# A change to a kernel

A Trainium2 kernel in raw Bass. Each change is traced through the code before it is run; then its result is given, and at the end why.

## The inputs

From the reference program:

~~~python
D_MODEL = 1024
BATCH = 1
SEQ = 512
DEPTH = 2
GRID_W = 64
NUM_MIXERS = 2
HEAD_DIM = 64
MIX_WIDTH = D_MODEL
A_HEADS = MIX_WIDTH // HEAD_DIM
A_WIN_ROWS = 8
A_WIN_COLS = 16
B_Q_HEADS = MIX_WIDTH // HEAD_DIM
B_KV_HEADS = 4
B_QBLK = 128
ROPE_THETA = 10000.0
ROPE_SECTION = HEAD_DIM // 2
PLE_DIM = 256
NORM_EPS = 1e-6
DEPTH_2 = 1
NSA_HEADS = 8
NSA_KV = 2
NSA_REP = NSA_HEADS // NSA_KV
RWKV_HEADS = 8
NSA_WIDTH = NSA_HEADS * HEAD_DIM
RWKV_WIDTH = RWKV_HEADS * HEAD_DIM
MIX_WIDTH_2 = NSA_WIDTH + RWKV_WIDTH
KV_WIDTH = NSA_KV * HEAD_DIM
ROPE_DIM = HEAD_DIM // 4
ROPE_THETA_2 = 500000.0
CMP_BLOCK = 32
CMP_STRIDE = 16
CMP_HIDDEN = 256
SEL_BLOCK = 64
SEL_TOPK = 8
WINDOW = 512
Q_BLOCK = 128
DECAY_RANK = 64
ICLR_RANK = 64
RWKV_SHIFT_WIDTH = 3 * RWKV_WIDTH + DECAY_RANK + ICLR_RANK
IN_SIZES = (NSA_WIDTH, KV_WIDTH, KV_WIDTH, KV_WIDTH, KV_WIDTH, KV_WIDTH, KV_WIDTH,
            3 * NSA_HEADS, NSA_WIDTH, RWKV_SHIFT_WIDTH, RWKV_WIDTH)
RMS_EPS = 1e-6
def setup_inputs(seed=0):
    out = dict(first_inputs(seed))
    for name, value in second_inputs(seed + 1).items():
        if name != "x":
            out[name + "_2"] = value
    return out
def setup_inputs(seed=0):
    import zlib
    import numpy as np
    out = dict(_drawn_inputs(seed))
    spreads = {}
    factors = {'norm_g': 5.456,
     'a_rpb': 6.865,
     'b_q_norm': 8.0,
     'b_k_norm': 8.0,
     'ple_norm_g': 12.869,
     'cmp_pos_k_2': 8.0,
     'cmp_w1_k_2': 3.064,
     'cmp_w2_k_2': 2.768,
     'cmp_pos_v_2': 5.071,
     'decay_up_2': 8.0,
     'k_k_2': 21.249,
     'gn_w_2': 2.815,
     'gn_b_2': 7.459}
    for name, (base, spread) in spreads.items():
        noise = np.random.default_rng([zlib.crc32(name.encode()), seed]).standard_normal(out[name].shape)
        drawn = base * np.exp(spread * noise) if base else spread * noise
        out[name] = __import__('jax').numpy.asarray(drawn.astype(out[name].dtype))
    for name, factor in factors.items():
        out[name] = (out[name] * factor).astype(out[name].dtype)
    return out
~~~

## The kernel

This version passes the check below. Parts that the changes do not touch are left out, as marked.

~~~python
import math
from contextlib import ExitStack
import numpy as np
import concourse.bass as bass
from concourse import mybir
F32 = mybir.dt.float32
F32R = mybir.dt.float32r
BF16 = mybir.dt.bfloat16
I32 = mybir.dt.int32
ALU = mybir.AluOpType
ACT = mybir.ActivationFunctionType
X = mybir.AxisListType.X
# ... lines 13 to 77 left out
def program(nc, A, out):
    ctx = ExitStack()
    with ctx:
# ... lines 81 to 103 left out
        arena = sb2("arena", [P, NARENA], (0, 12288), (16384, 9728))
# ... lines 105 to 231 left out
        def S(name):
            if name not in made:
                made[name] = sem(name)
            return made[name]
# ... lines 236 to 411 left out
        def _(pe):
# ... lines 413 to 1093 left out
            def state_step(i, c):
                k = 2 * i + c
                evacuated(pe, ("rm", i, c))
                pe.wait_ge(S("R_state"), k + 1)
                b = begin(("St", k), "v")
                for h in range(8):
                    e, j = 64 * (h % 2), h // 2
                    ins = mm(b[e:e + 64, j * 64:j * 64 + 64], MT[e:e + 64, c, j, :],
                             Sst[e:e + 64, k % 4, j * 64:j * 64 + 64], True, True)
                end(ins)
# ... lines 1104 to 1154 left out
            def spread_job(i):
                pe.wait_ge(S("R_gx"), i + 1)
                b = begin(("gb", i), "v")
                for j in range(4):
                    ins = nc.tensor.transpose(b[:, j * P:(j + 1) * P], bxg[:, j * P:(j + 1) * P], ident)
                end(ins)
# ... lines 1161 to 1169 left out
                product(("D4", i), "a", heads_a2, heads_d2, ("D2", "A2"))
                product(("A4", i), "a", heads_d2, heads_a2)
            def second_q(i):
                pe.wait_ge(S("R_q1"), i + 1)
                pe.wait_ge(S("R_plus"), 3 * i + 1)
                product(("Q2", i), "a", heads_i, heads_qa)
            def third_q(i):
                pe.wait_ge(S("R_plus"), 3 * i + 2)
                product(("Q3", i), "a", heads_j, heads_qb, ("Q2",))
            def far(i):
                product(("KT", i), "a", heads_e, heads_a2, ("QT",))
                product(("K", i), "a", heads_a2, heads_e)
            def far_q(i):
                product(("K2", i), "v", heads_a, heads_d, ("K",))
                pe.wait_ge(S("R_plus"), 3 * i + 3)
                product(("Q5", i), "a", heads_i, heads_qb)
            grams(0)
            token_major(0, (3, 2))
            out_part(0, 0, 0, 3)
            pe.wait_ge(S("R_rk"), 4)
            bonus_sums(0)
            bonus_sums(1)
            squares_of_near(0)
            values(0)
            bonus_sums(2)
            bonus_sums(3)
            out_part(0, 0, 0, 1)
            fourths(0)
            second_q(0)
            out_part(0, 1, 0, 1)
            product(("D8", 0), "v", heads_a, heads_d, ("A4",))
            out_part(0, 1, 0, 1)
            third_q(0)
            out_part(0, 1, 0, 1)
            product(("Q4", 0), "a", heads_d2, heads_qa, ("D8", "Q3"))
            out_part(0, 1, 0, 1)
            turned(0)
            out_part(0, 0, 1, 1)
            far(0)
            out_part(0, 0, 1, 2)
            far_q(0)
            token_major(0, (0, 1))
            out_part(0, 0, 1, 1)
            product(("RR", 0), "a", heads_d2, heads_qa, ("K2", "Q5"))
            for i in range(1, NT):
                p = i - 1
                early, late = beside[i]
                grams(i)
                solved(p)
                out_part(*early, 2)
                state_maps(p)
                state_adds(p)
                own_outputs(p)
                token_major(i, (3, 2))
                out_part(*early, 1)
                state_step(p, 0)
                squares_of_near(i)
                values(i)
                if p:
                    spread_job(p - 1)
                out_part(*early, 1)
                state_step(p, 1)
                fourths(i)
                second_q(i)
                out_part(*late, 1)
                product(("D8", i), "v", heads_a, heads_d, ("A4",))
                state_outputs(p)
                third_q(i)
                out_part(*late, 1)
                product(("Q4", i), "a", heads_d2, heads_qa, ("D8", "Q3"))
                mean_job(p)
                turned(i)
                out_part(*late, 1)
                far(i)
                out_part(*late, 1)
                far_q(i)
                square_job(p)
                token_major(i, (0, 1))
                product(("RR", i), "a", heads_d2, heads_qa, ("K2", "Q5"))
            cycle.append(NBANK - 1)
# ... lines 1250 to 1264 stand in the diff
            out_part(1, 1, 1, 2, hold=None)
            square_job(p)
            out_part(1, 0, 2, hold=None)
            spread_job(p)
            out_part(1, 1, 2, hold=None)
            for n in range(2):
                out_part(1, n, 3, hold=None)
        @block.scalar
        def _(act):
            xin = A["x"][0].rearrange("(r c) d -> c r d", r=GR)
            act.dma_start(x[:, 0, :], xin[0:CT]).then_inc(s_x[0], 16)
            act.wait_ge(S("vrow_zero"), 1)
            c = 0
            for src, n in rows:
                act.dma_start(vrow[c:c + n, :], src).then_inc(s_vrow, 16)
                c += n
            act.dma_start(x[:, 3, :], xin[3 * CT:]).then_inc(s_x[3], 16)
            def copy(o, i, scale=1.0):
                return nc.scalar.activation(o, i, ACT.Copy, scale=scale)
            nsq = [0]
            def square(tag, i, col, junk=junk, x=x):
                if nsq[0]:
                    act.wait_ge(S("squares_done"), nsq[0])
                nsq[0] += 1
                nc.scalar.activation(junk, x[:, i, :], ACT.Square, accum_out=stat[:, col + i:col + i + 1])\
                  .then_inc(S("squares_done"), 1)
                act.wait_ge(S("squares_done"), nsq[0])
                act.sem_inc(S("ss_" + tag), 1)
            def squares(tag, ready, col):
                for i in range(NT):
                    ready(i)
                    square(tag, i, col)
            split = [0]
            def high(upto):
                while split[0] < len(splits) and splits[split[0]] <= upto:
                    n = splits[split[0]]
                    raw_here(act, n)
                    if split[0] in (4, 5):
                        act.wait_ge(filled, J[("A", SEVEN[-1], ("6", "11")[split[0] - 4])] + 1)
                    elif split[0] >= NHI:
                        act.wait_ge(filled, half_last[splits[split[0] - NHI]] + 1)
                    m = halves[n][1][0] * halves[n][1][1]
                    nc.scalar.activation(rounded(high_slot(n)[:, 0:m]), raw_slot(n)[:, 0:m], ACT.Copy).then_inc(s_whi, 1)
                    split[0] += 1
            def high_half(tag, i, hf):
                evacuated(act, (tag, i, hf))
                nc.scalar.activation(rounded(tile_of(hTf, tag, i, hf)), tile_of(full[tag], tag, i, hf), ACT.Copy)\
                  .then_inc(S("hi_" + tag), 1)
            def high_tile(tag, i):
                for hf in range(2):
                    high_half(tag, i, hf)
            def head(tag, first, drain):
                high_tile(tag, 1)
                drain(0)
                high_tile(tag, 2)
                high(first + 1)
                drain(1)
                high_tile(tag, 3)
                drain(2)
                drain(3)
            def high_pair(j):
                nc.scalar.activation(rounded(o_high[:, T * j:T * j + T]), hT[:, j, :], ACT.Copy)\
                    .then_inc(S("o_high"), 1)
            def loaded(i):
                act.wait_ge(s_x[i], 16)
            for i in range(3):
                loaded(i)
                square("norm0", i, 0)
            key = "vec"
            b = take(act, key)
            give(copy(vec[:, :], b[:, 0:P]), key)
            high_tile("norm0", 0)
            high(0)
            loaded(3)
            square("norm0", 3, 0)
            def drain_v(n, i):
                key = ("Av", n, i)
                b = take(act, key)
                give(copy(va[:, i, 256 * (n - 8):256 * (n - 7)], b[:, 0:256]), key)
            high_tile("norm0", 1)
# ... lines 1345 to 1736 left out
            for i in range(NT + 1):
                p = i - 1
                if i:
# ... lines 1740 to 1743 left out
                    for c in range(2):
                        key = ("Bm", p, c)
                        b = take(act, key)
                        if p:
                            act.wait_ge(S("R_state"), 2 * p + 1)
# ... lines 1749 to 1798 left out
        def _(dve):
# ... lines 1800 to 2434 left out
            nc.vector.memset(Sst[:, 0, :], 0.0).then_inc(S("R_state"), 1)
# ... lines 2436 to 2464 left out
            def finish(i):
                key = ("gb", i)
                b = take(dve, key)
                y = yF[:, :, i * P:(i + 1) * P]
                give(TT(y, y, j4(b[:, :]), ALU.mult), key)
                evacuated(dve, key)
                dve.wait_ge(S("R_bonus"), i + 1)
                for j in range(4):
                    ts = slice(i * P, (i + 1) * P)
                    STT(yF[:, j, ts], yF[:, j, ts], vcol("gnw", j), rF[:, j, ts], ALU.mult, ALU.add)\
                        .then_inc(S("R_y"), 1)
            def gate(i):
                dve.wait_ge(S("R_y"), 4 * i + 4)
                ts = slice(i * P, (i + 1) * P)
                STT(mixB[:, :, ts], yF[:, :, ts], 0.5, Gr[:, :, ts], ALU.mult, ALU.mult).then_inc(S("R_done"), 1)
            def masks(i):
                for jj in range(2):
                    for e in range(2):
                        key = ("gr", i, jj, e)
                        h0 = 4 * jj + e
                        b = take(dve, key)
                        TT(ap(AE[:, h0, :], [(256, 2), (CH, 2), (1, CH)]), ap(b[:, :], [(256, 2), (0, 2), (1, CH)]),
                           ap(C("a16e16"), [(0, 2), (CH, 2), (1, CH)]), ALU.mult).then_inc(S("R_gram"), 1)
                        give(TT(ap(BX[:, i % 2, h0, 1, :], [(512, 2), (1, 3 * CH)]), ap(b[:, :], [(256, 2), (1, 3 * CH)], CH),
                                ap(C("gram"), [(0, 2), (1, 3 * CH)]), ALU.mult), key)
                for e in range(2):
                    key = ("gd", i, e)
                    b = take(dve, key)
                    if e:
                        TT(mAo, b[:, 256:512].rearrange("p (j t) -> p j t", j=4),
                           ap(C("a16e16"), [(0, 4), (1, CH)]), ALU.mult)
                    give(TT(ap(mD[:, e, :], [(2 * CH, 4), (1, CH)]), b[:, 0:256].rearrange("p (j t) -> p j t", j=4),
                            ap(C("a16t"), [(0, 4), (1, CH)]), ALU.mult), key)
            def maps(i):
                for c in range(2):
                    key = ("rm", i, c)
                    b = take(dve, key)
                    b = b[:, :].rearrange("p (j n) -> p j n", j=4)
                    TT(MT[:, c, :, :], b[:, :, 0:CH], ap(C("ident64"), [(0, 4), (1, CH)]), ALU.add)
                    give(TT(RHO[:, :, CH * c:CH * c + CH], b[:, :, CH:P], AR[:, :, i, 1, CH * c:CH * c + CH], ALU.add), key)
            def state(i, c):
                k = 2 * i + c
                key = ("St", k)
                b = take(dve, key)
                evacuated(dve, ("Bm", i, c))
                nx = Sst[:, (k + 1) % 4, :]
                give(TT(nx, b[:, 0:256], Bm[:, c, :], ALU.add), key)
                evacuated(dve, key)
                nv = nx.rearrange("p (j v) -> p j v", j=4)
                TT(nv, nv, ap(PC[:, :, k], [(8, 4), (0, 64)]), ALU.mult).then_inc(S("R_state"), 1)
            def outputs(i):
                key = ("Y2", i)
                b = take(dve, key)
                evacuated(dve, ("Y1", i, 1))
                yi = yF[:, :, i * P:(i + 1) * P]
                give(TT(yi, yi, b[:, :].rearrange("p (j t) -> p j t", j=4), ALU.add), key)
                evacuated(dve, key)
            def out_roots(i):
                v, y = stat[:, 24 + i:26 + i], stat[:, 32 + i:34 + i]
                link(TS(v, v, 1.0 / D, EPS, ALU.mult, ALU.add))
                rsqrt(y, v, stat[:, 36:38])
            def norm_out(i, a=0, b=D):
                STT(x_out[:, i, a:b], x_out[:, i, a:b], stat[:, 32 + i:33 + i], gb2[:, a:b], ALU.mult, ALU.mult)\
                    .then_inc(S("out_ready"), 1)
            masks(0)
            gateC(3, "R_tanh", Gr)
            dve.wait_ge(S("R_mix"), 13)
            for j in range(4):
                key = ("bb", j)
                b = take(dve, key)
                give(STT(rF[:, j, :], b[:, :], float(HD), vF[:, j, :], ALU.mult, ALU.mult), key)
            add_half(0, 0, 0)
            plus_one(("D8", 0), mD2)
            add_half(0, 1, 0)
            plus_one(("K2", 0), mD2)
            add_half(0, 0, 1)
            for i in range(1, NT):
                p = i - 1
                early, late = beside[i]
                masks(i)
                maps(p)
                state(p, 0)
                if p:
                    finish(p - 1)
                add_half(*early)
                state(p, 1)
                if p:
                    gate(p - 1)
                plus_one(("D8", i), mD2)
                outputs(p)
                centre(p)
                add_half(*late)
# ... lines 2557 to 2568 stand in the diff
            add_half(1, 1, 1)
            spread_of(p)
            add_half(1, 0, 2)
            finish(p)
            gate(p)
            add_half(1, 1, 2)
            dve.wait_ge(S("ss_out"), 2)
            out_roots(0)
            dve.wait_ge(s_gb[1], 16)
            norm_out(0)
            add_half(1, 0, 3)
            norm_out(1)
            add_half(1, 1, 3)
            dve.wait_ge(S("ss_out"), 3)
            TT(x_out[:, 2, :], x_out[:, 2, :], gb2[:, :], ALU.mult).then_inc(S("out_gained"), 1)
            dve.wait_ge(S("ss_out"), 5)
            link(TT(stat[:, 27:28], stat[:, 27:28], stat[:, 28:29], ALU.add))
            out_roots(2)
            dve.sem_inc(S("out_roots"), 1)
            norm_out(3, 0, 512)
            norm_out(3, 512, D)
        @block.gpsimd
        def _(pool):
            pool.dma_start(cst[:, 0:P], A["cst"][:, 0:P]).then_inc(s_ident, 16)
            pool.dma_start(rpb_in[0:16, 0:465], A["a_rpb"][0].rearrange("h a b -> h (a b)")).then_inc(s_rpb, 16)
            pool.wait_ge(s_rpbr, 2)
            pool.dma_start(scratch, rrev).then_inc(s_scr, 16)
            def load_bias(h):
                src = bass.AP(scratch.tensor, h * 1024 + 49, [[1, 16], [64, 8], [1, 512]])
                pool.dma_start(ext[:, h % 2, :], src).then_inc(s_ext[h % 2], 16)
            def lower(n0, n1=None):
                for n in range(n0, (n0 if n1 is None else n1) + 1):
                    if n in splits:
                        pool.wait_ge(s_whi, splits.index(n) + 1)
                        m = halves[n][1][0] * halves[n][1][1]
                        for o in range(0, m, m // 4):
                            r = raw_slot(n)[:, o:o + m // 4]
                            nc.gpsimd.tensor_tensor(rounded(r), r, read_back(high_slot(n)[:, o:o + m // 4]), ALU.subtract)\
                                .then_inc(s_wlo, 1)
            def low_half(tag, i, hf, n):
                pool.wait_ge(S("hi_" + tag), n)
                v = tile_of(low[tag], tag, i, hf)
                nc.gpsimd.tensor_tensor(rounded(v), tile_of(full[tag], tag, i, hf), read_back(tile_of(hTf, tag, i, hf)),
                                        ALU.subtract).then_inc(S("lo_" + tag), 1)
            def low_tiles(tag):
                for i in range(3):
                    for hf in range(2):
                        low_half(tag, i, hf, 2 * i + hf + 1)
            def low_pair(l, j):
                pool.wait_ge(S("o_high"), 8 * l + j + 1)
                nc.gpsimd.tensor_tensor(rounded(hT[:, j, :]), hT[:, j, :], read_back(o_high[:, T * j:T * j + T]), ALU.subtract)\
                    .then_inc(S("o_low"), 1)
            def low_embedding(l):
                pool.wait_ge(S("pw_high"), l + 1)
                nc.gpsimd.tensor_tensor(rounded(pw_lo), pw_lo, read_back(pw_hi), ALU.subtract).then_inc(S("pw_low"), 1)
            for hf in range(2):
                low_half("norm0", 0, hf, hf + 1)
            lower(0)
            for i in range(1, NT):
                for hf in range(2):
                    low_half("norm0", i, hf, 2 * i + hf + 1)
            for l in range(NT):
                pool.wait_ge(s_x[l], 16)
            pool.dma_start(cst[:, P:], A["cst"][:, P:]).then_inc(s_cst, 16)
            lower(1)
            pool.dma_start(w2[:, 0, :, :], A["cmp_w2_k_2"][0].rearrange("(b p) d -> p b d", p=P)).then_inc(s_small, 16)
            pool.dma_start(w2[:, 1, :, :], A["cmp_w2_v_2"][0].rearrange("(b p) d -> p b d", p=P)).then_inc(s_small, 16)
            pool.wait_ge(S("squares_done"), NT)
            for i in range(4):
                nc.gpsimd.memset(bias[i][0:64, 256:384], NEG).then_inc(S("bias_edge"), 1)
            pool.wait_ge(s_scr, 16)
            load_bias(0)
            load_bias(1)
            lower(2, 3)
            pool.wait_ge(s_cst, 16)
            mask = C("nbr")
            for h in range(16):
                if h in (2, 4):
                    for m in range(4) if h == 2 else range(4, 7 * len(SEVEN)):
                        if m % 7 not in (4, 5):
# ... lines 2649 to 2797 left out
~~~

## The check

Each version is built for the chip and then run in the instruction-level simulator with its race detector on. The run must end, and the outputs must be finite and agree with the reference within bounds. A version can fail by a data race, a semaphore race, a deadlock, NaN or inf, wrong values, a read of memory that it has not written, or a refusal by the build. The simulator fills memory that was never written with NaN and refuses most reads of bytes that still belong to an earlier tile.

## Change 1, to the kernel above

~~~diff
--- before.py
+++ after.py
@@ -1250,15 +1250,15 @@
             p = NT - 1
             solved(p)
             out_part(1, 1, 0, 2, hold=None)
-            spread_job(p - 1)
             state_maps(p)
             state_adds(p)
             own_outputs(p)
             out_part(1, 1, 0, 2, hold=None)
             state_step(p, 0)
             out_part(1, 0, 1, 2, hold=None)
-            state_step(p, 1)
+            spread_job(p - 1)
             out_part(1, 0, 1, 2, hold=None)
+            pe.wait_ge(S("R_state"), 2 * p + 2)
             state_outputs(p)
             out_part(1, 1, 1, 2, hold=None)
             mean_job(p)
@@ -2557,12 +2557,11 @@
                 plus_one(("K2", i), mD2)
                 spread_of(p)
             p = NT - 1
-            finish(p - 1)
-            gate(p - 1)
             maps(p)
             add_half(1, 1, 0)
             state(p, 0)
-            state(p, 1)
+            finish(p - 1)
+            gate(p - 1)
             add_half(1, 0, 1)
             outputs(p)
             centre(p)
~~~

### Trace

1. Hunk 1 (PE tail, `p = 3`): `spread_job(2)` moves from before `state_maps(3)` to after the first half of `out_part(1, 0, 1, ...)`. `state_step(3, 1)`, the producer of PSUM key `("St", 7)`, disappears. `pe.wait_ge(S("R_state"), 8)` is added before `state_outputs(3)`. Hunk 2 (DVE tail): `finish(2)` and `gate(2)` move after `state(3, 0)`, and `state(3, 1)` disappears. This touches `Sst`, `Bm`, `PC`, `yF`, `rF`, `mixB`, `R_state`, `R_y` and `R_done`.

2. R_state arithmetic. The memset gives 1, and each `state(i, c)` adds 1 through its final TT. `state(0,0)` gives 2, `state(1,1)` (k=3) gives 5, and `state(3,0)` (k=6) gives 8. Nothing now produces 9. The new wait needs `2*3+2 = 8`, which is reached. On the scalar side, `act.wait_ge(S("R_state"), 2 * p + 1)` at p=3 needs 7, already given by k=5. No printed wait needs 9. Some regions that might hold one are left out, and no printed line implies such a wait.

3. Is the dropped state needed? `state(3,1)` wrote `Sst[:, 8 % 4 = 0, :]`, the state after the last chunk. Chunks 6 and 7 start from slots 2 and 3. Slot 3 is written by `state(3,0)` as `(6+1) % 4`. The only printed consumer that would take slot 0 next is a step for k=8, which does not exist. The body of `state_outputs` is left out; its added guard of 8 matches a read of slots 2 and 3. The old program ran `state_outputs(3)` after only the PE wait of 8 inside `state_step(3,1)`. Slot 0 with value 9 was therefore not guaranteed by any printed wait.

4. Which waits leave with `state_step(3,1)`? Written in its body are `evacuated(pe, ("rm", 3, 1))` and the R_state wait of 8. The first covered `MT` for c=1, now unread, and also `RHO` columns 64..127, which the outputs product plausibly reads. Is RHO still ordered? DVE runs `maps(3)`, `add_half(1,1,0)`, then `state(3,0)`. ScalarE and VectorE queues are strict FIFO, but that alone does not establish data visibility. Inside `state`, `evacuated(dve, key)` follows the St6 `give`, after the gives of both rm keys, before the TT that raises R_state to 8. If the evacuation count is cumulative per engine, the new wait carries the rm evacuation. The helper is left out; its use as a count after earlier gives fits that reading.

5. Does removing `state(3,1)` unpair anything? The producer `begin(("St",7),"v")` and consumer `take(dve, ("St",7))` vanish together. `evacuated(dve, ("Bm",3,1))` also vanishes; it protected a read that is gone. Scalar still drains Bm(3,1), so the PSUM bank is released. `outputs(3)` keeps its own `evacuated(dve, ("Y1", 3, 1))`.

6. Could PE and DVE now wait in a circle? PE order: rm, rm, Bm, Y1, out(1,1,0) end, St6, out(1,0,1) open, gb2, out(1,0,1) end, Y2. DVE order: rm, rm, out(1,1,0), St6, gb2, out(1,0,1), Y2. The takes follow PE completions. gb2 needs `R_gx >= 3`, supplied by `spread_of(2)` at the end of trip i=3, before the tail. gb2 occupies the place St7 had while the out bank is open, and is again a DVE-drained "v" key. No additional bank is held at that point.

7. Does late `finish(2)` harm `bxg`? `spread_of(3)` comes after `add_half(1,1,1)`, while `finish(2)` takes gb2 before it. That take means the transposes have finished reading. `R_bonus >= 3` is unchanged.

8. Is `R_y` still ordered? It rises by 4 in `finish(2)` to 12, and `gate(2)` waits `4*2+4 = 12` directly after. `finish(3)` comes much later, so no other increment can meet that wait. `outputs(3)` touches yF tile 3, columns 384..511; finish touches tile 2, columns 256..383.

9. Who needs `mixB` tile 2? `gate(2)` raises R_done to 3. PE between the old and new place runs out_part for row tiles 0 and 1 only; tile 2 starts at `out_part(1, 0, 2)`, after `mean_job(3)`. Tile 1 was gated at i=3 by `gate(1)`. DVE reaches `gate(2)` after St6, which PE issues before any tile 2 work, so no cycle exists.

10. Weighing: arithmetic, pairing and order hold. The riskiest new access is `state_outputs(3)` reading Sst slot 3 and RHO without the old rm wait, closed by `pe.wait_ge(S("R_state"), 2 * p + 2)` after `evacuated(dve, key)` in `state`. The residual risk is an unseen wait on R_state 9, which would hang, or one on St7. The forecast is a pass.

Verdict before the run: it passes the check (chance of passing: 85 in 100).

### Result

The version passed the check. It also gave the right result on a Trainium2 chip.

## Why change 1 passed

A near version failed with a data race:

~~~text
RaceCondition: Single-core race (core 0)
READ(arena) without proper synchronization with prior op WRITE(arena) which is DVE instruction #1371, but this READ is only synchronized with DVE instructions through #1369.
Prior Instruction I-15155 : DVE TensorTensor wait:S[drained_by_vector]>=358 out=[dt.float32@arena_set+26560:[[27968, 128], [1, 256]]] in=[dt.float32@arena_set+26560:[[27968, 128], [1, 256]], dt.float32@stat_set+550:[[640, 128], [8, 4], [0, 64]]] op=AluOpType.mult  update:S[R_state]++1
[cut]
~~~

From that version to this one:

~~~diff
--- before.py
+++ after.py
@@ -1259,4 +1259,5 @@
             spread_job(p - 1)
             out_part(1, 0, 1, 2, hold=None)
+            pe.wait_ge(S("R_state"), 2 * p + 2)
             state_outputs(p)
             out_part(1, 1, 1, 2, hold=None)
~~~

The change drops `state_step(p, 1)`. Its body held `pe.wait_ge(S("R_state"), k + 1)`, which with k = 7 waits for 8. Since `state_outputs(p)` comes later on the same PE stream, that wait also ordered it after `state(3, 0)`. With the step gone, the order needs its own line: `pe.wait_ge(S("R_state"), 2 * p + 2)`, again 8. The count is 1 from the memset plus 7 from k = 0 to 6, so 8 is reached exactly when k = 6 has finished `Sst` slot 3.

The near version lacks only that line. Its message names a DVE TensorTensor with `op=AluOpType.mult`, 256 columns in place, and `update:S[R_state]++1`. That is the last instruction of `state`. The message does not name the reader; it is likely PE in `state_outputs(3)` reading slot 3 for chunk 7. It was synchronised with DVE only through #1369, short of the multiply #1371.

The rule, from the message, is that a read must be synchronised with the prior write of those bytes. The dropped result would have gone to slot 0 for a chunk 8 that does not exist. `finish(2)` and `gate(2)` still precede any printed PE use of `mixB` row tile 2.

The trace in hindsight. The forecast was right. Step 4 with step 10 decided it: the lost wait of 8 and the added line that restores it. Recounted: R_state 2, 5 and 8 after k = 0, 3 and 6; slots 2 and 3 for chunks 6 and 7; R_y 12 after three calls of `finish`.

Step 4's cumulative evacuation count was a guess from a left-out helper; the near message's `wait:S[drained_by_vector]>=358` fits it. Steps 3, 4 and 6 also leaned on the left-out bodies of `state_outputs` and `spread_of`. The pass settles the doubt over an unseen wait on R_state 9 or on St7: none blocks the run.

To carry over. When a step with an unneeded result is removed from an engine's stream, list the semaphore waits inside it and check whether a later reader on that engine relied on them, here `state_outputs` on R_state 8.
